# A change to a kernel

A Trainium2 kernel in raw Bass. Each change is traced through the code before it is run; then its result is given, and at the end why.

## The inputs

From the reference program:

~~~python
D_MODEL = 1024
BATCH = 1
SEQ = 256
DEPTH = 2
N_A_LAYERS = max(1, DEPTH // 2)
N_B_LAYERS = DEPTH - N_A_LAYERS
A_HEADS = D_MODEL // 128
A_HEAD_DIM = 64
A_V_DIM = 2 * A_HEAD_DIM
A_QK_WIDTH = A_HEADS * 2 * A_HEAD_DIM
A_V_WIDTH = A_HEADS * A_V_DIM
LAMBDA_INIT_BASE = 0.8
LAMBDA_INIT_AMP = 0.6
LAMBDA_INIT_RATE = 0.3
ROPE_THETA = 500000.0
ROT_DIM = A_HEAD_DIM // 4
B_HEADS = D_MODEL // 64
B_HEAD_DIM = 64
B_WIDTH = B_HEADS * B_HEAD_DIM
D_FF = -(-8 * D_MODEL // (3 * 256)) * 256
Q_BLOCK = 128
EPS = 1e-6
DEPTH_2 = 1
GRID_W = 64
CTX_LEN = 256
N_HEADS_M = 4
D_MLSTM = 1024
HEAD_DIM_M = D_MLSTM // N_HEADS_M
MLSTM_CHUNK = 128
CONV_W = 3
N_GROUPS_S = 4
D_SGU = 1024
GROUP_DIM_S = D_SGU // N_GROUPS_S
SGU_CHUNK = 128
D_FF_2 = 2816
N_MOD = 9
POS_BASE = 10000.0
F_BIAS_LO = 3.0
F_BIAS_HI = 6.0
PROJ_SIZES = (D_MLSTM, D_MLSTM, D_MLSTM, 4 * N_HEADS_M, D_MLSTM, D_SGU, D_SGU, D_MODEL, D_MODEL)
N_STATE_PIECES = 4
D_PROJ = sum(PROJ_SIZES)
def setup_inputs(seed=0):
    out = dict(first_inputs(seed))
    for name, value in second_inputs(seed + 1).items():
        if name != "x":
            out[name + "_2"] = value
    return out
def setup_inputs(seed=0):
    import zlib
    import numpy as np
    out = dict(_drawn_inputs(seed))
    spreads = {}
    factors = {'a_lambda_q2': 28.426,
     'a_subln_g': 2.877,
     'kv_norm_g': 15.724,
     'ffn_post_g': 3.616,
     'ctx_2': 8.0,
     'c_ctx_2': 5.57,
     'b_ada_2': 8.0,
     'g_ffn1_2': 8.0,
     'g_mix_2': 8.0,
     'b_gates_2': 2.862,
     'conv_qk_w_2': 64.0,
     'conv_qk_b_2': 64.0,
     'g_head_2': 64.0,
     'g_sgu_2': 8.0,
     'b_s_2': 8.0,
     'g_ffn2_2': 8.0}
    for name, (base, spread) in spreads.items():
        noise = np.random.default_rng([zlib.crc32(name.encode()), seed]).standard_normal(out[name].shape)
        drawn = base * np.exp(spread * noise) if base else spread * noise
        out[name] = __import__('jax').numpy.asarray(drawn.astype(out[name].dtype))
    for name, factor in factors.items():
        out[name] = (out[name] * factor).astype(out[name].dtype)
    return out
~~~

## The kernel

This version passes the check below. Parts that the changes do not touch are left out, as marked.

~~~python
import numpy as np
import concourse.bass as bass
from concourse import mybir
from contextlib import ExitStack
F32 = mybir.dt.float32
F32R = mybir.dt.float32r
ALU = mybir.AluOpType
ACT = mybir.ActivationFunctionType
AX = mybir.AxisListType.X
P = 128
D = 1024
T = 256
DFF = 2816
NF = DFF // P
NRAW = 5
# ... lines 16 to 24 left out
VEC = {}
# ... lines 26 to 28 left out
    VEC[_n] = (_r, _k)
# ... lines 30 to 34 left out
NV = 232
# ... lines 36 to 69 left out
def positions():
    t = np.arange(T)
    r, col = (t // 64).astype(np.float32), (t % 64).astype(np.float32)
# ... lines 73 to 79 left out
    def up(self, *what):
        self.n += self.by
        self.value[what] = self.n
        return self.sem, self.by
    def at(self, *what):
        return self.sem, self.value[what] if self.known else 1
# ... lines 86 to 88 left out
    def then_inc(self, sem, n):
        return self
NOTHING = Nothing()
class Engine:
    def __init__(self, e=None):
        self.e, self.seen = e, {}
    def wait_ge(self, sem, v):
        if self.seen.get(id(sem), 0) < v:
            self.seen[id(sem)] = v
            if self.e is not None:
                self.e.wait_ge(sem, v)
    def dma(self, dst, src):
        return NOTHING if self.e is None else self.e.dma_start(dst, src)
    def mm(self, o, l, r, start, stop, skip=False):
        return NOTHING if self.e is None else self.e.matmul(o, l, r, start=start, stop=stop, skip_group_check=skip)
    def tr(self, o, i, ident):
        return NOTHING if self.e is None else self.e.transpose(o, i, ident)
    def act(self, o, i, fn, bias=0.0, scale=1.0, acc=None):
        if self.e is None:
            return NOTHING
        if acc is None:
            return self.e.activation(o, i, fn, bias=bias, scale=scale)
        return self.e.activation(o, i, fn, bias=bias, scale=scale, accum_out=acc)
    def tt(self, o, a, b, f):
        return NOTHING if self.e is None else self.e.tensor_tensor(o, a, b, f)
# ... lines 114 to 121 left out
    def dot(self, o, junk, a, b):
        return NOTHING if self.e is None else self.e.tensor_tensor_reduce(junk, a, b, 1.0, 0.0, ALU.mult, ALU.add, o)
# ... lines 124 to 143 left out
def program(nc, I, out):
    ctx = ExitStack()
    with ctx:
        base = (nc.sbuf_base + 63) // 64 * 64
        limit = nc.sbuf_usable_end
        def at(name, shape, off, dt=F32):
            n = 1
            for s in shape[1:]:
                n *= s
            assert off + 4 * n <= limit, (name, off + 4 * n - limit)
            return nc.alloc_sbuf_tensor_at(name, list(shape), dt, offset=off)
# ... lines 155 to 166 left out
        fixed = Region(base)
        RAW = [fixed(f"raw{i}", [P, 2048]) for i in range(NRAW)]
        WH = [fixed(f"wh{i}", [P, 1024], F32R) for i in range(NHL)]
        WL = [at(f"wl{i}", [P, 2048], base + 8192 * i, F32R) for i in range(NRAW)]
        X = fixed("X", [P, 2, D])
        CG = fixed("CG", [P, NV])
        MODS = fixed("MODS", [P, 72, 2])
# ... lines 174 to 178 left out
        fixed.o += 2 * 8 * T * 4 + 256
        AB = fixed("AB", [P, 40])
# ... lines 181 to 192 stand in the diff
        HTH = f_("HTH", [P, NF, T], F32R)
        HTL = f_("HTL", [P, NF, T], F32R)
# ... lines 195 to 200 left out
        VA = a_("VA", [P, 2, D])
# ... lines 202 to 205 left out
        c_ = Region(r1)
# ... lines 207 to 213 left out
        r2 = c_.o
        HCH = c_("HCH", [P, 8, T], F32R)
# ... lines 216 to 221 stand in the diff
        w_ = Region(at0, at0 + 2048)
# ... lines 223 to 227 left out
        LI = k_("LI", [P, 2, 8])
        LF = k_("LF", [P, 2, 8])
# ... lines 230 to 236 stand in the diff
        mkT = m_("mkT", [P, 8, T])
        mk = m_("mk", [P, 2, D])
        mv = m_("mv", [P, 2, 4, 257])
        Hm = m_("Hm", [P, 2, D])
        DE = [m_(f"DE{i}", [P, 4, P]) for i in range(2)]
# ... lines 242 to 244 left out
        NUM = [n_(f"NUM{i}", [P, 257]) for i in range(6)]
# ... lines 246 to 249 left out
        VV = at("VV", [P, 2, D], r2)
# ... lines 251 to 260 left out
        def signal(name, by=1):
# ... lines 262 to 280 stand in the diff
        def col(name, k=0):
            o, _ = VEC[name]
# ... lines 283 to 295 left out
        def hidden_ready(name, h0=0):
# ... lines 297 to 314 left out
        A_TICKS, B_TICKS, U_TICKS, H_TICKS = ticks(4, 3), ticks(8, 3), ticks(4, 2), ticks(4, 3)
# ... lines 316 to 319 left out
        ctx_groups = ((0, 8), (8, 16), (16, 22))
# ... lines 321 to 327 stand in the diff
        cosb = GB[:, 0:T].unsqueeze(1).to_broadcast([P, 2, T])
        sinb = GB[:, T:2 * T].unsqueeze(1).to_broadcast([P, 2, T])
        def const(v):
            return lambda k: v
# ... lines 332 to 338 stand in the diff
                for sig, what in frees:
# ... lines 340 to 354 left out
            def look_ahead(depth=2):
                k = ready_pieces[0]
                held = sum(PIECES[j][3] for j in range(pieces[0], min(k, len(PIECES))))
                g = ready_subs[0] + 1 - NHL
# ... lines 359 to 365 stand in the diff
                j, a, b, _ = SUBS[g]
                return WL[j % NRAW][:, a:b]
            def piece(src, nk, nn, split=True):
                j = pieces[0]
                pieces[0] += 1
                n = nk * nn
                cuts = [] if not split else [(0, n // 2), (n // 2, n)] if n > 1024 else [(0, n)]
                gs = list(range(subs[0], subs[0] + len(cuts)))
                subs[0] += len(cuts)
                if j == len(PIECES):
                    PIECES.append((src, nk, nn, split, gs))
                    SUBS.extend([j, a, b, 0] for a, b in cuts)
                while split and ready_pieces[0] <= j and ready_pieces[0] < len(PIECES):
                    present()
                    own_first[0] = False
                return j, gs
# ... lines 382 to 411 left out
            def moving(key, wt, row, n, kts, o, XH, XL, nk, ready):
                _, gs = piece(wsrc(wt, row + kts[0], len(kts), n, 512), len(kts), 512)
                last = kts[-1] == nk - 1
# ... lines 415 to 418 left out
            def sums(key, gs, order, kts, o, XH, XL, nk, ready):
                per = len(kts) // len(gs)
                last = kts[-1] == nk - 1
# ... lines 422 to 473 left out
            def gate_row(name, half, v, who):
                o = take(name, half)
                pe.wait_ge(*v_out.at("mods", 2 * v + half))
                for z in range(4):
                    c = 8 * v + 4 * half + z
                    m = pe.tr(o[:, z * P:z * P + P], MODS[:, c, who:who + 1].to_broadcast([P, P]), con("id"))
                m.then_inc(*p_small.up(name, half))
                give((name, half), a_out, name, "g", half)
# ... lines 482 to 497 left out
            def gates(name, XH, XL, ready, tm):
# ... lines 499 to 576 left out
            def attention_b(p, phase):
# ... lines 578 to 586 left out
                for hd in (2 * p, 2 * p + 1):
                    S, P_ = SA[2 * hd % 8], SA[2 * hd % 8 + 1]
                    if phase == 1:
                        o = ps("bs", hd)
                        pe.wait_ge(*v_att.at("bm", hd))
# ... lines 592 to 597 left out
                if phase == 2:
# ... lines 599 to 602 left out
                    for hd, a, S, v in pair:
                        pe.wait_ge(*v_att.at("bw", hd))
# ... lines 605 to 614 left out
            def norm_steps(*want):
                look_ahead(3)
                own_first[0] = True
                yield None
                own_first[0] = False
                yield want
            def block1_ffn(layer):
                n = f"f{layer}"
# ... lines 623 to 631 stand in the diff
                    o = [take(n, "tr", kp) for kp in range(4)]
# ... lines 633 to 714 left out
            def spatial():
# ... lines 716 to 722 left out
                pe.wait_ge(*d_bs.at("bs"))
                pe.tr(o[:, 0:4], BSR[:, :], C[0:4, 0:4]).then_inc(*p_small.up("bs"))
                give(("bs4",), v_small, "bs")
                yield
                for t in range(2):
                    for g2 in range(2):
                        o = take("sg", t, g2)
                        pe.wait_ge(*a_small.at("ws"))
# ... lines 731 to 740 left out
            def main():
                yield None
                look_ahead()
                pe.wait_ge(*d_id.at())
                to_halves("h0", blocks_of(OA), lambda t, k: v_norm.at("n0", t))
                yield None
                values = rows("av", wqkv, 2048, head("h0"), tail("h0"), 8, half_ready("h0"), lambda t, n0: (a_out, "av", t, n0))
                tick = iter(A_TICKS)
                for q, step in enumerate(A_STEPS):
# ... lines 750 to 756 left out
                                attention_a(p, phase)
# ... lines 758 to 771 stand in the diff
                for i in range(4):
                    stationary(("bk", i), I["kv_w"], 256 * i, head("hk"), tail("hk"), half_ready("hk"))
                    give(("bk", i), a_out, "bk", i)
                    yield 0
                for q, _ in enumerate(rows("bv", I["kv_w"], 1024, head("hk"), tail("hk"), 8, half_ready("hk"),
                                           lambda t, n0: (a_out, "bv", t, n0))):
# ... lines 778 to 784 stand in the diff
                    if step == "t":
# ... lines 786 to 788 left out
                    else:
                        stationary(("bq", step), I["b_w_q"][0], 256 * step, head("hq"), tail("hq"), half_ready("hq"))
                        give(("bq", step), a_out, "bq", step)
# ... lines 792 to 798 stand in the diff
                to_halves("hm", blocks_of(Hm), normed_ready("nm"), shifted=True)
                yield "gap", 1
# ... lines 801 to 814 left out
                side = rows("vv", win, 5136, head("hm"), tail("hm"), 8, half_ready("hm"), lambda t, n0: (a_out, "vv", t, n0))
# ... lines 816 to 837 left out
                sp = spatial()
# ... lines 839 to 846 left out
                gb = rows("lb", I["w_branch_b_2"][0], 0, head("hb"), tail("hb"), 8, half_ready("hb"),
# ... lines 848 to 868 left out
            def columns(n):
                o = take("col", n)
                pe.wait_ge(*d_cst.at())
                pe.wait_ge(*a_small.at("ada", n))
                for z in range(4):
# ... lines 874 to 880 stand in the diff
                    if half == 1 and n == 16:
                        booked["l", "g", 0] = piece(wsrc(I["w_ffn2_in_2"][0], 0, 8, 0, 256), 8, 256)
# ... lines 883 to 886 left out
                    raw = RAW[j % NRAW][:, :].rearrange("p (k n) -> p k n", k=4)
                    pe.wait_ge(*landed[j % NRAW].at(j))
                    pe.wait_ge(*a_small.at("cT"))
# ... lines 890 to 892 left out
                    m.then_inc(*ada_mm.up(j))
                    look_ahead()
# ... lines 895 to 910 stand in the diff
                yield 0
                for h0, h1 in ctx_groups:
# ... lines 913 to 922 stand in the diff
                    yield from rows(n + "d", I["w_ffn1_out_2"][0], 0, HCH, HCL, h1 - h0, hidden_ready(n, h0),
                                    lambda t, n0: (v_out, n + "d", t, n0), h0)
                yield 0
                to_halves("c2", blocks_of(YC), normed_ready("c2"), shifted=True)
                yield 0
                yield from gates("cg", head("c2"), tail("c2"), half_ready("c2"), FT[0])
                crows = lambda i: FT[i % 2][:, :]
                yield from conv_feats("cc", 1024, head("c2"), tail("c2"), half_ready("c2"), crows)
                to_rows("cc", 3, crows(3))
                yield 0
                yield from rows("cv", win, 2048, head("c2"), tail("c2"), 8, half_ready("c2"), lambda t, n0: (a_out, "cv", t, n0))
                for s in range(2):
                    for tick in U_TICKS:
                        for u, phase in tick:
                            if phase == 1:
                                d = u // 2
# ... lines 939 to 948 stand in the diff
                if own_first[0]:
                    LATE.add(len(steps))
            def ada_columns():
                if ada_open[0]:
                    next(streams["k"])
                    own_ops_first()
# ... lines 955 to 974 stand in the diff
                own_ops_first()
                steps.append("c")
            def filled(n):
# ... lines 978 to 984 stand in the diff
                if own_first[0]:
                    LATE.add(len(steps))
# ... lines 987 to 992 stand in the diff
                        ada_columns()
                if want is None:
                    continue
# ... lines 996 to 1003 stand in the diff
                    for _ in range(want[1]):
                        if own_first[0]:
                            LATE.add(len(steps))
# ... lines 1007 to 1018 stand in the diff
                        HELD.add(len(steps) - 1)
                elif want == 0 or want[0] == "side":
                    zeros += 1
                    rest_steps[0] = max(0, rest_steps[0] - 1)
                    last = until[want[1]] if want != 0 else 0
# ... lines 1024 to 1031 left out
                        if rest_steps[0] == 0:
                            ctx_step()
# ... lines 1034 to 1039 stand in the diff
            def split_due(step):
                while turn[0] < len(SUBS) and SUBS[turn[0]][3] <= step:
# ... lines 1042 to 1046 left out
                    act.wait_ge(*landed[j % NRAW].at(j))
                    act.act(WH[g % NHL][:, 0:b - a], RAW[j % NRAW][:, a:b], ACT.Copy).then_inc(*cast.up(g))
# ... lines 1049 to 1061 left out
            def to_shifted(name, scale, shift, temps):
                for kp in range(4):
                    tm, o = temps[kp % 2], ps(name, "tr", kp)
                    act.wait_ge(*turned.at(name, kp))
                    if kp >= 2:
                        act.wait_ge(*v_half.at(name, kp - 2))
# ... lines 1068 to 1079 left out
            def rows_out(name, dst):
                def evict(t, n0):
                    row_end(name, t, n0)
                    act.act(dst[:, t, n0:n0 + 512], ps(name, t, n0)[:, :], ACT.Copy).then_inc(*a_out.up(name, t, n0))
                return evict
            def value_rows(name, V):
                def evict(t, n0):
                    row_end(name, t, n0)
                    act.act(V[:, t, n0 // 256:n0 // 256 + 2, 0:256],
                            ps(name, t, n0)[:, :].rearrange("p (h d) -> p h d", h=2), ACT.Copy).then_inc(
                        *a_out.up(name, t, n0))
                return evict
            def square_rows(name):
                def evict(t, n0):
                    c = t + n0 // 256
                    row_end(name, t, n0)
                    if n0:
                        act.wait_ge(*a_norm.at(name, "sq", t, 0))
                    act.act(MT[t][:, :], ps(name, t, n0)[:, :], ACT.Square, acc=AB[:, 34 + c:35 + c]).then_inc(
                        *a_norm.up(name, "sq", t, n0))
# ... lines 1100 to 1113 left out
            def gate_row(name, half, G, factor):
                act.wait_ge(*p_small.at(name, half))
                act.act(G[:, 512 * half:512 * half + 512], ps(name, half)[:, :], ACT.Copy, 0.0, factor).then_inc(
                    *a_out.up(name, "g", half))
# ... lines 1118 to 1139 left out
            def gates(name):
# ... lines 1141 to 1182 left out
                        act.act(TA[h % 2][:, 0:384], ps("at", h)[:, 0:384], ACT.Copy).then_inc(*a_att.up("ta", h))
# ... lines 1184 to 1207 left out
                        act.act(S[:, :], ps("bs", hd)[:, 0:384], ACT.Exp).then_inc(*a_att.up("ba", hd))
# ... lines 1209 to 1268 left out
                act.act(WST[:, :, :].rearrange("p g t -> p (g t)"), ps("ws")[:, :], ACT.Copy).then_inc(
                    *a_small.up("ws"))
# ... lines 1271 to 1306 left out
            def main():
# ... lines 1308 to 1319 left out
                values, tick = rows(8, rows_out("av", VA)), iter(A_TICKS)
# ... lines 1321 to 1386 left out
                side = rows(8, rows_out("vv", VV))
# ... lines 1388 to 1414 left out
                sp = spatial()
# ... lines 1416 to 1428 left out
                gb = rows(8, nothing)
# ... lines 1430 to 1446 left out
                act.wait_ge(*g_out.at("ld", "x", 0))
                act.act(YF[:, 0, :], X[:, 0, :], ACT.Square, acc=small(S_MAIN, 1)).then_inc(*a_norm.up("end", "sq", 0))
                yield
                act.wait_ge(*g_out.at("ld", "x", 1))
# ... lines 1451 to 1459 left out
                act.wait_ge(*a_norm.at("end", 1))
# ... lines 1461 to 1473 stand in the diff
                evict(16)
# ... lines 1475 to 1486 stand in the diff
                to_shifted("c1", mod_scale(1), mod_shift(0, 1), FT)
                yield
# ... lines 1489 to 1498 stand in the diff
                    yield from rows(h1 - h0, nothing)
                yield from normed("c2", XC, YC, small(S_CTX, 16), v_out.at("d16d", "x", 1), g_out.at("d16d", "x", 1))
# ... lines 1501 to 1508 left out
                for s in range(2):
                    for tick in U_TICKS:
# ... lines 1511 to 1518 left out
                                    scaled(f"cu{s}", d, scan_tile(s, d), h, cv, FT[h % 2])
# ... lines 1520 to 1526 stand in the diff
                    split_due(i)
# ... lines 1528 to 1532 left out
        def vector_program(dve):
            turn, held_rest = [0], REST_LAST[:1]
            def split_due(step):
                while turn[0] < len(SUBS) and SUBS[turn[0]][3] <= step and turn[0] not in held_rest:
# ... lines 1537 to 1540 left out
                    dve.tt(WL[j % NRAW][:, a:b], RAW[j % NRAW][:, a:b], WH[g % NHL][:, 0:b - a].bitcast(F32),
                           ALU.subtract).then_inc(*rest.up(g))
            def next_after(i):
                i.then_inc(*link.up())
                dve.wait_ge(*link.here())
# ... lines 1546 to 1607 left out
            def gated(name, G, gname, x, temps):
                def evict(t, n0):
                    row_end(name, t, n0)
                    dve.wait_ge(*a_out.at(gname, "g", n0 // 512))
                    if n0:
                        dve.wait_ge(*(v_out.at(name, "x0", t) if (name, t) == ("lo", 1) else g_out.at(name, "x", t)))
                    tm, xs = temps[t][:, :], x[:, t, n0:n0 + 512]
                    dve.tt(tm, ps(name, t, n0)[:, :], G[:, n0:n0 + 512], ALU.mult).then_inc(*v_out.up(name, t, n0))
                    if n0:
                        dve.wait_ge(*v_out.at(name, t, n0))
                        dve.tt(xs, xs, tm, ALU.add).then_inc(*v_out.up(name, "x", t))
# ... lines 1619 to 1642 left out
            def scaled_rows(name, gb, M):
                def evict(t, n0):
                    row_end(name, t, n0)
                    dve.wait_ge(*d_gb.at(gb))
                    dve.wait_ge(*a_norm.at(name, "sq", t, n0))
                    dve.tt(M[:, t, n0:n0 + 512], ps(name, t, n0)[:, :], GB[:, n0:n0 + 512], ALU.mult).then_inc(
                        *v_norm.up(name, "mg", t, n0))
                    if name == "f1d" and n0 == 0:
                        dve.wait_ge(*d_pos.at("pos"))
                        dve.tt(X[:, t, :], X[:, t, :], POS[:, t, :], ALU.add).then_inc(*v_norm.up("pos", t))
                        dve.wait_ge(*v_norm.at("pos", t))
# ... lines 1654 to 1795 left out
                        dve.stt(P_[:, :], ps("bs", hd)[:, 0:384], 0.0, S[:, :], ALU.max, ALU.add).then_inc(
                            *v_att.up("bp", hd))
# ... lines 1798 to 1807 left out
                    dve.ts(SA[2 * hd % 8][:, :].bitcast(I32), ps("bs", hd)[:, 0:384].bitcast(I32), 0x7FFFFFFF,
                           ALU.bitwise_and).then_inc(*v_att.up("b0", hd))
# ... lines 1810 to 1826 left out
            def scan_head(s, h, phase):
                for d in range(2):
                    t = scan_tile(s, d)
                    gb, n4 = GS[:, 5 if d else 10, :], 2 * (h % 3) + d
                    N = NUM[n4]
                    if phase == 0:
                        E = DE[d][:, h, :]
# ... lines 1834 to 1947 left out
            def main():
# ... lines 1949 to 2033 left out
                side = rows(8, nothing)
# ... lines 2035 to 2061 left out
                sp = spatial()
# ... lines 2063 to 2069 left out
                gb = rows(8, branch_b)
# ... lines 2071 to 2082 left out
                evict = gated("lo", GB, "g5", X, MT)
# ... lines 2084 to 2096 left out
                evict = gated("ld", GB, "gl", X, MT)
# ... lines 2098 to 2103 left out
                dve.wait_ge(*d_gf.at("gf"))
# ... lines 2105 to 2116 left out
                dve.wait_ge(*g_out.at("ld", "x", 1))
                dve.stt(YF[:, 1, 0:512], X[:, 1, 0:512], small(S_MAIN + 10, 1), XC[:, 0, 0:512], ALU.mult, ALU.mult
                        ).then_inc(*v_norm.up("end", 1, 0))
            def total_of(n):
                parts = ps("col", n)[:, :].rearrange("p (z g w) -> p z w g", z=4, g=4)[:, :, 0:2, :]
                total = small(S_MOD, 8).rearrange("p (z w) -> p z w", z=4)
                b0 = VEC["b_ada_2"][0] + 4 * n
                if n > 0:
                    dve.wait_ge(*v_out.at("mods", n - 1))
                dve.wait_ge(*ada_mm.at("col", n))
                next_after(dve.red(total, parts, ALU.add))
                dve.wait_ge(*d_vec.at("vec"))
# ... lines 2129 to 2135 stand in the diff
                yield
                yield
                yield
# ... lines 2139 to 2147 stand in the diff
                yield
# ... lines 2149 to 2151 left out
                for h0, h1 in ctx_groups:
                    n = f"d{h0}"
                    if h0 == 16:
                        dve.wait_ge(*d_wg.at("wg"))
# ... lines 2156 to 2165 left out
                dve.wait_ge(*g_out.at("d16d", "x", 1))
# ... lines 2167 to 2175 left out
                for s in range(2):
                    for tick in U_TICKS:
                        for u, phase in tick:
                            if phase == 1:
                                d = u // 2
# ... lines 2181 to 2187 stand in the diff
                    split_due(i)
# ... lines 2189 to 2193 left out
        def gpsimd_program(pool):
# ... lines 2195 to 2203 left out
            def hidden(name, temps, H, L, pairs, h0):
                for c in pairs:
# ... lines 2206 to 2208 left out
                    pool.tt(L[:, k:k + 2, :], two(temps[c % 2][:, :]), H[:, k:k + 2, :].bitcast(F32), ALU.subtract
                            ).then_inc(*g_out.up(name, "hl", c))
                    yield
            def gated(name, x, temps):
                def evict(t, n0):
                    if n0 == 0:
                        xs = x[:, t, 0:512]
                        pool.wait_ge(*v_out.at(name, t, 0))
                        pool.tt(xs, xs, temps[t][:, :], ALU.add).then_inc(*g_out.up(name, "x", t))
                return evict
            def conv_scale():
                for i in range(4):
                    dst = mqT[:, 2 * i:2 * i + 2, :].rearrange("p k t -> p (k t)")
                    pool.wait_ge(*a_out.at("cq", i))
                    pool.ts(dst, dst, 0.0625, ALU.mult).then_inc(*g_out.up("cq", i))
# ... lines 2224 to 2259 left out
            def main():
# ... lines 2261 to 2318 left out
                sp = spatial()
# ... lines 2320 to 2327 left out
                gb = rows(8, nothing)
# ... lines 2329 to 2335 left out
                evict = gated("lo", X, MT)
# ... lines 2337 to 2341 left out
                pool.dma(XC[:, 0, :], I["g_final_2"].partition_broadcast(P)).then_inc(*d_gf.up("gf"))
# ... lines 2343 to 2345 left out
                evict = gated("ld", X, MT)
# ... lines 2347 to 2356 left out
            def ada():
# ... lines 2358 to 2366 stand in the diff
            def context():
                yield
                yield
                for h0, h1 in ctx_groups:
                    n = f"d{h0}"
                    yield from hidden(n, FT, HCH, HCL, range(h0 // 2, h1 // 2), h0)
                    if h0 == 0:
                        for _ in range(2):
                            yield
                    yield from rows(h1 - h0, gated(n + "d", XC, FT))
                yield
                yield
                pool.wait_ge(*v_out.at("d16d", "x", 1))
                pool.mset(cv[:, :, :, 256:257], 1.0)
                pool.mset(MST[:, :], 0.0).then_inc(*g_small.up("mst"))
                for _ in range(6):
                    yield
                for _ in range(4):
                    yield
                yield
                for _ in rows(8, nothing):
                    yield
                for s in range(2):
                    for tick in U_TICKS:
                        yield
# ... lines 2392 to 2398 stand in the diff
            sp.dma(X[:, :, :], I["x"][0].rearrange("(t p) d -> p t d", p=P)).then_inc(*d_x.up("x"))
            for j, (src, nk, nn, split, _) in enumerate(PIECES):
                if j >= NRAW:
# ... lines 2402 to 2407 stand in the diff
                    *landed[j % NRAW].up(j))
                if j == 1:
                    sp.dma(LV[:, :], I["vec"][:, NV:NV + 256]).then_inc(*d_lam.up("lam"))
                    sp.dma(C[:, P:CK], I["cst"][:, P:CK]).then_inc(*d_cst.up())
            for t, q in ((0, 0), (0, 1), (1, 0)):
                z = slice(512 * q, 512 * q + 512)
                sp.wait_ge(*v_norm.at("end", t, q))
                sp.dma(out[0, t * P:t * P + P, z], YF[:, t, z]).then_inc(*d_out.up(t, q))
            sp.wait_ge(d_out.sem, 64)
        for _ in range(2):
# ... lines 2418 to 2441 left out
            gpsimd_program(Engine(eng))
# ... lines 2443 to 2449 stand in the diff
def kernel(**inputs):
# ... lines 2451 to 2455 left out
    arrays, args = {}, {}
    for name in _INS:
        arrays[name] = _np.ascontiguousarray(inputs[name])
# ... lines 2459 to 2464 stand in the diff
        args[name] = nc.dram_tensor(f"in_{name}_dram", a.shape, _mybir.dt.from_np(a.dtype), kind="ExternalInput").ap()
# ... lines 2466 to 2469 left out
~~~

## The check

Each version is built for the chip and then run in the instruction-level simulator with its race detector on. The run must end, and the outputs must be finite and agree with the reference within bounds. A version can fail by a data race, a semaphore race, a deadlock, NaN or inf, wrong values, a read of memory that it has not written, or a refusal by the build. The simulator fills memory that was never written with NaN and refuses most reads of bytes that still belong to an earlier tile.

## Change 1, to the kernel above

~~~diff
--- before.py
+++ after.py
@@ -181,12 +181,12 @@
         C = fixed("C", [P, CK])
         SM = fixed("SM", [P, 208])
         MT = [fixed(f"MT{i}", [P, 512]) for i in range(2)]
+        CBX = at("CBX", [P, D], fixed.o)
         FT = [fixed(f"FT{i}", [P, 512]) for i in range(2)]
-        at0 = fixed.o
-        AT = fixed("AT", [P, 512])
         GB = fixed("GB", [P, D])
         cT = fixed("cT", [P, 8, 32])
         SG = [fixed(f"SG{i}", [P, 512]) for i in range(2)]
+        JUNK = nc.alloc_sbuf_tensor_at("JUNK", [P, D], mybir.dt.bfloat16, offset=fixed.o - 2048)
         r0 = fixed.o
         r1 = r0 + 45 * 1024 + 544
         f_ = Region(r0 + 288, r1)
@@ -216,6 +216,10 @@
         HCL = c_("HCL", [P, 8, T], F32R)
         YC = at("YC", [P, 2, D], r2)
         GC = c_("GC", [P, D])
+        top = c_.o
+        at0 = c_.o
+        AT = c_("AT", [P, 512])
+        CB = at("CB", [P, D], at0)
         k_ = Region(r2)
         ckv = k_("ckv", [P, 2, D])
         cv = k_("cv", [P, 2, 4, 257])
@@ -230,7 +234,7 @@
         GS = k_("GS", [P, 12, 16])
         rT = k_("rT", [8, T])
         MST = k_("MST", [P, 24])
-        assert k_.o <= c_.o
+        assert k_.o <= top
         CS = at("CS", [P, 2, 8, 257], r1)
         m_ = Region(r0, r1)
         mqT = m_("mqT", [P, 8, T])
@@ -262,19 +266,20 @@
             every.append(Signal(ctx.enter_context(nc.semaphore(f"s_{name}")), by))
             return every[-1]
         landed = [signal(f"landed{i}", 16) for i in range(NRAW)]
-        d_x, d_id, d_cst, d_vec, d_lam, d_gb, d_ctx, d_bg, d_wg, d_pos, d_ws, d_bs, d_gf, d_out = (
-            signal(n, 16) for n in ("x", "id", "cst", "vec", "lam", "gb", "ctx", "bg", "wg", "pos", "ws", "bs",
-                                    "gf", "out"))
+        d_x, d_id, d_cst, d_vec, d_lam, d_gb, d_cb, d_cbx, d_ctx, d_bg, d_wg, d_pos, d_ws, d_bs, d_gf, d_out = (
+            signal(n, 16) for n in ("x", "id", "cst", "vec", "lam", "gb", "cb", "cbx", "ctx", "bg", "wg", "pos", "ws",
+                                    "bs", "gf", "out"))
         consumed, tile0, ada_mm, turned, scored, scanned, p_small = (
             signal(n) for n in ("consumed", "tile0", "ada_mm", "turned", "scored", "scanned", "p_small"))
         cast, a_turned, a_out, a_norm, a_att, a_scan, a_small = (
             signal(n) for n in ("cast", "a_turned", "a_out", "a_norm", "a_att", "a_scan", "a_small"))
-        rest, v_half, v_out, v_norm, v_att, v_scan, v_small, link = (
-            signal(n) for n in ("rest", "v_half", "v_out", "v_norm", "v_att", "v_scan", "v_small", "link"))
+        rest, dotted, dotted_x, v_half, v_out, v_norm, v_att, v_scan, v_small, link = (
+            signal(n) for n in ("rest", "dotted", "dotted_x", "v_half", "v_out", "v_norm", "v_att", "v_scan", "v_small", "link"))
         g_out, g_norm, g_att, g_small = (
             signal(n) for n in ("g_out", "g_norm", "g_att", "g_small"))
         PIECES, SUBS, BANK, GROUP, ORDER, LATE, HELD = [], [], {}, {}, [], set(), set()
         CONV_FIRST, REST_LAST = set(), []
+        WIDE = {}
         def con(name):
             o, w = CC[name]
             return C[:, o:o + w]
@@ -321,7 +326,7 @@
         wqkv, win = I["a_w_qkv"][0], I["w_in_2"][0]
         GATE_PE = (9, 15)
         BOTH = (("d0", "g", 0), ("e", "g", 0), ("cq", 0), ("l", "g", 0))
-        ADA_AT = ((7, 14, 20), (8, 15))
+        WIDE_ROUNDS, BOTH_TO = range(4, 16), 10
         SIDE = [0, 1, 0, 0, 0, 0, 0, 1, 1, 0, 0, 0, 0, 0]
         I32 = mybir.dt.int32
         SWAP = list(range(8, 16)) + list(range(8)) + list(range(16, 32))
@@ -332,7 +337,7 @@
         def tensor_program(pe):
             free = [(i, ()) for i in range(8)]
             pieces, subs, ready_pieces, ready_subs = [0], [0], [0], [0]
-            used, booked = set(), {}
+            used, booked, undotted = set(), {}, set()
             steps = []
             def take(*key):
                 b, frees = free.pop(0)
@@ -359,7 +364,7 @@
                 while k < len(PIECES) and not PIECES[k][3]:
                     k += 1
                 j = k - NRAW
-                loading = j < pieces[0]
+                loading = j < pieces[0] and j not in undotted
                 if held < depth and (g < 0 or g in used) and loading:
                     present()
             def rest_half(g):
@@ -623,9 +628,11 @@
                 to_halves(n, blocks_of(YF), normed_ready("n" + n))
                 yield "gap", 1
                 for q, _ in enumerate(hidden(n, I["ffn_w_gate_up"][layer], head(n), tail(n), half_ready(n), range(11))):
-                    yield "ada" if q in ADA_AT[layer] else 0 if layer else ("side", "gates")
+                    wide_due[0] = int(q in (2, 4) or q > 4 and q % 4 < 3) if layer == 0 else 1
+                    yield 0 if layer else ("side", "gates")
                 for q, _ in enumerate(rows(n + "d", I["ffn_w_down"][layer], 0, HTH, HTL, NF, hidden_ready(n))):
-                    yield "ctx" if layer and q == 3 else "ada" if q == 5 else 0
+                    wide_due[0] = int(q < 11) if layer == 0 else int(q < 2)
+                    yield "ctx" if layer and q == 3 else 0
                 yield from norm_steps("gap", 2)
             def block2_ffn(n, w_in, w_out, first):
                 if not first:
@@ -758,14 +765,14 @@
                     else:
                         stationary(("aqk", step), wqkv, 256 * step, head("h0"), tail("h0"), half_ready("h0"))
                         give(("aqk", step), a_out, "aqk", step)
-                    yield ("ada+fill" if q == 15 else "held fill" if q == 16 else "ctx") if q in (14, 15, 16) else None if step == "t" else ("side", "d0")
+                    yield ("fill" if q == 15 else "held fill" if q == 16 else "ctx") if q in (14, 15, 16) else None if step == "t" else ("side", "d0")
                 own_first[0] = False
-                yield "gap+ada", 1
+                yield "gap", 1
                 to_halves("ha", blocks_of(OA), lambda t, k: (a_norm if t else v_norm).at("oa", t, k))
                 yield "gap", 1
                 for q, _ in enumerate(rows("aw", I["a_w_o"][0], 0, head("ha"), tail("ha"), 8, half_ready("ha"))):
                     yield 0
-                yield from norm_steps("gap+ada", 2)
+                yield from norm_steps("gap", 2)
                 yield from block1_ffn(0)
                 to_halves("hk", blocks_of(OA), normed_ready("n1"))
                 yield "gap", 1
@@ -778,7 +785,7 @@
                     yield None
                     own_first[0] = held[0] = q == 2
                 own_first[0] = True
-                yield "ada"
+                yield "fill"
                 own_first[0] = False
                 tick = iter(B_TICKS)
                 for step, then in zip(B_STEPS, B_STEPS[1:] + (0,)):
@@ -792,7 +799,7 @@
                         yield 0
                 yield "gap", 1
                 yield from rows("bw", I["b_w_o"][0], 0, head("ho"), tail("ho"), 8, half_ready("ho"))
-                yield from norm_steps("gap+ada", 2)
+                yield from norm_steps("gap", 2)
                 yield from block1_ffn(1)
                 yield from block2_ffn("e", I["w_ffn1_in_2"][0], I["w_ffn1_out_2"][0], True)
                 yield from norm_steps("gap", 2)
@@ -874,7 +881,7 @@
                     m = pe.tr(o[:, z * P:z * P + P], AT[:, z * P:z * P + P], con("id"))
                 m.then_inc(*ada_mm.up("col", n))
                 give(("col", n), v_out, "mods", n)
-            ada_count, ada_open, own_first, held = [0], [False], [False], [False]
+            ada_count, ada_open, own_first, held, wide_due = [0], [False], [False], [False], [0]
             def products(n):
                 o = take("ada", n)
                 for half in range(2):
@@ -895,16 +902,27 @@
                 GROUP["ada", n] = j
                 give(("ada", n), a_small, "ada", n)
             def ada():
-                for n in range(18):
+                for n in (0, 1, 2, 3, 16, 17):
                     yield from products(n)
                     yield 0
                     if n > 15:
                         columns(n)
                         yield 0
             def ada_turns():
-                for n in range(16):
+                for n in range(4):
                     columns(n)
                     yield 0
+            def wide():
+                yield 0
+                yield 0
+                for n in WIDE_ROUNDS:
+                    for half in range(2):
+                        at = 512 * (n - 4) + 256 * half
+                        WIDE[n, half], _ = piece(I["w_adaT"][at:at + 256, :].rearrange("(z p) k -> p z k", p=P), 2, D,
+                                                 False)
+                        undotted.add(WIDE[n, half])
+                        yield 0
+                        yield 0
             def ctx_main():
                 yield 0
                 to_halves("c1", blocks_of(YC), normed_ready("c1"), shifted=True)
@@ -913,10 +931,9 @@
                     n = f"d{h0}"
                     for q, _ in enumerate(hidden(n, I["w_ffn1_in_2"][0], head("c1"), tail("c1"), half_ready("c1"),
                                                  range(h0 // 2, h1 // 2))):
-                        if h0 == 0 and q == 7:
-                            gate_row("gc", 0, 2, 1)
                         yield 0
                     if h0 == 0:
+                        gate_row("gc", 0, 2, 1)
                         yield 0
                         gate_row("gc", 1, 2, 1)
                         yield 0
@@ -939,10 +956,11 @@
                                 for h in (2 * (u % 2), 2 * (u % 2) + 1):
                                     update(f"cu{s}", d, scan_tile(s, d), h, ckv, FT[h % 2])
                         yield 0
-            streams = {"m": main(), "c": ctx_main(), "a": ada(), "k": ada_turns()}
+            streams = {"m": main(), "c": ctx_main(), "a": ada(), "k": ada_turns(), "w": wide()}
             light = {0: 1, 1: 1, 10: 1, 11: 1, 38: 2, 39: 1, **{q: 1 for q in range(40, 46)}, 50: 1,
                      **{q: 1 for q in range(55, 65)}}
-            needs = {1: 4, 8: 5, 10: 6, 28: 10}
+            needs = {1: 4, 10: 5, 11: 6, 12: 10}
+            wide_at = [0]
             until = {"d0": 2, "gates": 12, "conv": 51, "end": 65}
             ctx_at, rest_steps, due = [0], [0], [0]
             def own_ops_first():
@@ -955,20 +973,31 @@
                     steps.append("k")
                     ada_open[0] = False
                     ada_count[0] += 1
+            def wide_steps(n):
+                for _ in range(n):
+                    next(streams["w"])
+                    wide_at[0] += 1
+                    steps.append("w")
+                    if wide_at[0] % 2 == 0:
+                        undotted.clear()
+            def rounds_done():
+                return ada_count[0] if ada_count[0] < 4 else 4 + max(0, wide_at[0] - 2) // 4
             def ada_step():
                 ada_columns()
-                if ada_count[0] < 16:
+                if ada_count[0] < 4:
                     next(streams["a"])
                     own_ops_first()
                     steps.append("a")
                     ada_open[0], due[0] = True, int(zeros < 12)
             def ctx_step():
                 at = ctx_at[0]
-                if ada_count[0] + ada_open[0] < needs.get(at, 0):
+                if ada_count[0] + ada_open[0] < min(4, needs.get(at, 0)):
                     ada_step()
                     return
-                if ada_count[0] < needs.get(at, 0):
+                if ada_count[0] < min(4, needs.get(at, 0)):
                     ada_columns()
+                if rounds_done() < needs.get(at, 0):
+                    return
                 ctx_at[0] += 1
                 rest_steps[0] = light.get(at, 0)
                 next(streams["c"])
@@ -978,7 +1007,7 @@
                 goal = pieces[0] + n
                 while pieces[0] < goal and ctx_at[0] < 55 and ctx_at[0] not in light:
                     ctx_step()
-                if pieces[0] < goal:
+                if pieces[0] < goal and ada_count[0] < 4:
                     ada_step()
             zeros = 0
             for want in streams["m"]:
@@ -987,6 +1016,8 @@
                     if held[0]:
                         HELD.add(len(steps))
                 steps.append("m")
+                wide_steps(wide_due[0])
+                wide_due[0] = 0
                 if want == 0 or want is not None and want[0] == "side":
                     due[0] -= 1
                     if due[0] < 0:
@@ -996,8 +1027,6 @@
                 if want == "drain":
                     while ctx_at[0] < 65:
                         ctx_step()
-                elif want == "ada":
-                    ada_step()
                 elif want == "ctx":
                     ctx_step()
                 elif want != 0 and want[0] == "last":
@@ -1007,12 +1036,6 @@
                             HELD.add(len(steps))
                         next(streams["a"])
                         steps.append("a")
-                elif want != 0 and want[0] == "gap+ada":
-                    filled(want[1])
-                    ada_step()
-                elif want == "ada+fill":
-                    ada_step()
-                    filled(1)
                 elif want in ("fill", "held fill"):
                     filled(1)
                     if want != "fill":
@@ -1034,6 +1057,7 @@
                 else:
                     filled(want[1])
             steps.append("m")
+            assert wide_at[0] == 2 + 4 * len(WIDE_ROUNDS), wide_at
             ORDER[:] = steps
         def scalar_program(act):
             turn = [0]
@@ -1461,13 +1485,13 @@
                 act.dma(out[0, P:2 * P, 512:1024], YF[:, 1, 512:1024]).then_inc(*d_out.up(1, 1))
                 yield
             def ada():
-                def evict(n):
+                def evict(n, last=None):
                     act.wait_ge(*ada_mm.at(GROUP.get(("ada", n), 0)))
-                    if n > 0:
-                        act.wait_ge(*ada_mm.at("col", n - 1))
+                    if last is not None:
+                        act.wait_ge(*ada_mm.at("col", last))
                     act.act(AT[:, :], ps("ada", n)[:, :], ACT.Copy).then_inc(*a_small.up("ada", n))
-                for n in range(16):
-                    evict(n)
+                for n in range(4):
+                    evict(n, n - 1 if n else None)
                     yield
                 act.wait_ge(*p_small.at("mg", "z"))
                 act.wait_ge(*v_small.at("mg", "t"))
@@ -1475,12 +1499,22 @@
                 yield
                 yield
                 yield
-                evict(17)
+                evict(17, 16)
                 yield
                 yield
             def ada_turns():
-                for n in range(16):
-                    yield
+                for n in range(4):
+                    yield
+            def wide():
+                yield
+                act.wait_ge(*d_cb.at("cb"))
+                act.act(CB[:, :], CB[:, :], ACT.Silu).then_inc(*a_small.up("cb"))
+                act.wait_ge(*d_cbx.at("cbx"))
+                act.act(CBX[:, :], CBX[:, :], ACT.Silu).then_inc(*a_small.up("cbx"))
+                yield
+                for _ in WIDE_ROUNDS:
+                    for _ in range(4):
+                        yield
             def context():
                 yield from normed("c1", XC, YC, small(S_CTX, 16), d_ctx.at("ctx"))
                 act.wait_ge(*v_norm.at("abc1"))
@@ -1489,10 +1523,9 @@
                 for h0, h1 in ctx_groups:
                     n = f"d{h0}"
                     for q, _ in enumerate(hidden(n, SG[1], FT, HCH, range(h0 // 2, h1 // 2), h0)):
-                        if h0 == 0 and q == 7:
-                            gate_row("gc", 0, GC, 0.5)
                         yield
                     if h0 == 0:
+                        gate_row("gc", 0, GC, 0.5)
                         yield
                         gate_row("gc", 1, GC, 0.5)
                         yield
@@ -1520,7 +1553,7 @@
                         yield
             act.dma(CG[:, :], I["vec"][:, 0:NV]).then_inc(*d_vec.up("vec"))
             act.dma(C[:, 0:P], I["cst"][:, 0:P]).then_inc(*d_id.up())
-            streams = {"m": main(), "c": context(), "a": ada(), "k": ada_turns()}
+            streams = {"m": main(), "c": context(), "a": ada(), "k": ada_turns(), "w": wide()}
             ended = []
             for i, s in enumerate(ORDER):
                 if i not in LATE:
@@ -2129,7 +2162,7 @@
                 dve.tt(MODS[:, 4 * n:4 * n + 4, :], total, CG[:, b0:b0 + 4].unsqueeze(2).to_broadcast([P, 4, 2]),
                        ALU.add).then_inc(*v_out.up("mods", n))
             def ada():
-                for n in range(16):
+                for n in range(4):
                     yield
                 yield
                 total_of(16)
@@ -2139,9 +2172,36 @@
                 total_of(17)
                 yield
             def ada_turns():
-                for n in range(16):
+                for n in range(4):
                     total_of(n)
                     yield
+            def wide():
+                yield
+                yield
+                dve.wait_ge(*a_small.at("cb"))
+                dve.wait_ge(*a_small.at("cbx"))
+                for n in WIDE_ROUNDS:
+                    who = 2 if n < BOTH_TO else 1
+                    for half in range(2):
+                        j = WIDE.get((n, half), 0)
+                        for z in range(2):
+                            q, raw = 4 * n + 2 * half + z, RAW[j % NRAW][:, D * z:D * z + D]
+                            if z == 0:
+                                dve.wait_ge(*landed[j % NRAW].at(j))
+                            if who == 2:
+                                if q > 4 * WIDE_ROUNDS[0]:
+                                    dve.wait_ge(*dotted_x.at(q - 1))
+                                dve.dot(MODS[:, q, 1:2], JUNK[:, :], raw, CBX[:, :]).then_inc(*dotted_x.up(q))
+                            m = dve.dot(MODS[:, q, 0:1], raw, raw, CB[:, :])
+                            if z == 1:
+                                m.then_inc(*dotted.up(j))
+                            if z == 1 and half == 1:
+                                b0 = VEC["b_ada_2"][0] + 4 * n
+                                dve.wait_ge(*dotted.at(j))
+                                dve.tt(MODS[:, 4 * n:4 * n + 4, 0:who], MODS[:, 4 * n:4 * n + 4, 0:who],
+                                       CG[:, b0:b0 + 4].unsqueeze(2).to_broadcast([P, 4, who]), ALU.add).then_inc(
+                                    *v_out.up("mods", n))
+                            yield
             def context():
                 dve.wait_ge(*d_ctx.at("ctx"))
                 normed("c1", XC, YC, S_CTX)
@@ -2181,7 +2241,7 @@
                                 for h in (2 * (u % 2), 2 * (u % 2) + 1):
                                     update(f"cu{s}", d, scan_tile(s, d), h, s == 0)
                         yield
-            streams = {"m": main(), "c": context(), "a": ada(), "k": ada_turns()}
+            streams = {"m": main(), "c": context(), "a": ada(), "k": ada_turns(), "w": wide()}
             ended = []
             for i, s in enumerate(ORDER):
                 if i not in LATE and i not in CONV_FIRST:
@@ -2358,9 +2418,19 @@
                 for n in range(22):
                     yield
             def ada_turns():
-                for n in range(15):
-                    yield
-                pool.wait_ge(*ada_mm.at("col", 15))
+                for n in range(3):
+                    yield
+                pool.wait_ge(*ada_mm.at("col", 3))
+                pool.dma(CB[:, :], I["c_2"][0].partition_broadcast(P)).then_inc(*d_cb.up("cb"))
+                yield
+            def wide():
+                pool.wait_ge(*g_out.at("d0", "hl", 2))
+                pool.wait_ge(*g_out.at("d0", "hl", 3))
+                pool.dma(CBX[:, :], I["c_ctx_2"].partition_broadcast(P)).then_inc(*d_cbx.up("cbx"))
+                yield
+                for _ in range(4 * len(WIDE_ROUNDS)):
+                    yield
+                pool.wait_ge(*v_out.at("mods", 15))
                 pool.dma(BG[:, :], I["b_gates_2"][0].partition_broadcast(P)).then_inc(*d_bg.up("bg"))
                 pool.dma(WG[:, :, :], win[:, 3072:3088].rearrange("(k p) n -> p k n", p=P)).then_inc(*d_wg.up("wg"))
                 yield
@@ -2392,7 +2462,7 @@
             pool.mset(cT[:, :, :], 0.0).then_inc(*g_small.up("cT"))
             pool.wait_ge(*d_x.at("x"))
             pool.dma(GB[:, 0:2 * T], I["cst"][:, CK:CW]).then_inc(*d_gb.up("rot"))
-            streams = {"m": main(), "c": context(), "a": ada(), "k": ada_turns()}
+            streams = {"m": main(), "c": context(), "a": ada(), "k": ada_turns(), "w": wide()}
             ended = [s for s in ORDER if next(streams[s], "end") == "end"]
             assert ended == ["m"], ended
         def sync_program(sp):
@@ -2402,6 +2472,8 @@
                     _, _, _, was_split, gs = PIECES[j - NRAW]
                     if was_split:
                         sp.wait_ge(*consumed.at(gs[-1]))
+                    elif j - NRAW in WIDE.values():
+                        sp.wait_ge(*dotted.at(j - NRAW))
                     else:
                         sp.wait_ge(*ada_mm.at(j - NRAW))
                 sp.dma(RAW[j % NRAW][:, 0:nk * nn].rearrange("p (k n) -> p k n", k=nk), src).then_inc(
@@ -2443,7 +2515,7 @@
 _INS = [
     "x", "a_w_qkv", "a_w_o",
     "kv_w", "b_w_q", "b_w_o", "mix_post_g", "ffn_post_g", "ffn_w_gate_up", "ffn_w_down",
-    "ctx_2", "w_ada_2", "w_ffn1_in_2", "w_ffn1_out_2", "w_in_2",
+    "c_2", "c_ctx_2", "ctx_2", "w_ada_2", "w_ffn1_in_2", "w_ffn1_out_2", "w_in_2",
     "b_gates_2", "g_sgu_2", "w_s_2", "b_s_2", "w_branch_a_2",
     "w_branch_b_2", "w_out_2", "w_ffn2_in_2", "w_ffn2_out_2", "g_final_2",
 ]
@@ -2459,6 +2531,7 @@
     arrays["cst"] = constants()
     arrays["pos"] = positions()
     arrays["vec"] = vectors(inputs)
+    arrays["w_adaT"] = _np.ascontiguousarray(_np.asarray(inputs["w_ada_2"])[0, :, 2048:8192].T)
     ins = {}
     for name, a in arrays.items():
         ins[f"in_{name}_dram"] = a
~~~

### Trace

1. Hunks in order.
 - Layout: CBX [P,1024] F32 is laid over FT[0..1]. AT moves from `fixed` to the end of `c_`, with CB [P,1024] at AT's offset. JUNK bf16 [P,1024] is laid over SG[1]. The `k_` bound becomes `top`.
 - Signals d_cb, d_cbx, dotted and dotted_x are added, and a dict WIDE.
 - Tensor: `undotted` gates look_ahead. `wide_due` replaces the "ada" wants. `ada` covers rounds 0-3, 16, 17, and `wide` covers rounds 4-15. `gate_row("gc",0)` moves one step later, and `needs` changes.
 - Scalar, vector and gpsimd each gain a `wide` stream.
 - Sync waits on `dotted` for wide pieces.
 - Host: c_2, c_ctx_2 and w_adaT are added.

2. Do the stream lengths agree? Tensor `wide` yields 2 + 12·2·2 = 50. Scalar gives 1+1+48, vector 2+48, gpsimd 1+48+1. All are 50, so no stream ends early and `ended == ["m"]` is not disturbed by "w".

3. Does `assert wide_at[0] == 2 + 4 * len(WIDE_ROUNDS)` hold? Hidden over range(11) yields two steps per pair, as the old `q == 7` over four pairs shows, so q is 0..21. Layer 0 hidden: q=2, 4, then 5..21 without 7, 11, 15, 19, giving 2+13 = 15. Layer 0 down: `q < 11` gives 11 if `rows` with 22 k-tiles yields at least 11 (six groups of up to four, two column halves: 12). Layer 1: 22+2 = 24. The sum 15+11+24 is 50, which meets the assert.

4. Index and value check. w_adaT is rows 2048..8191 of the transposed weight. `at = 512*(n-4)+256*half` with `(z p) k -> p z k` puts feature 512n+256half+128z+p on partition p. The result goes to `MODS[:, q]` with q = 4n+2half+z, and 128q+p is the same feature. First q=16, last q=63. Each row is 1024 long against silu(c) on all partitions. Column 0 is c_2, and column 1 is c_ctx_2, matching `gate_row("gc", ..., 1)`. For n≥10 only column 0 is written. The context visibly uses vectors 0, 1 and 2, and its second modulation fits within rounds 6-9. The bias add covers `0:who`. The values agree.

5. Can gpsimd block on itself at its first "w"? It waits `g_out.at("d0","hl",3)`, which its context stream issues at context index 9. Index 0 goes with a `("side", "d0")` want. Then come "ctx" (1), "fill" (2), "held fill" (3), "gap" 1 (4), "gap" 1 (5), `norm_steps("gap", 2)` (6, 7), and the gap in block1_ffn(0) (8), if each step takes one piece; the first `("side", "gates")` want of that layer gives index 9. A step that takes none makes `filled` run another. The first "w" follows q=2 of that layer, after index 9. The wait is therefore behind its increment.

6. Is CBX safe over FT? Waiting on hl 2 and 3 covers the last reads of both temps, since gpsimd's subtraction reads the temp after the H half exists. Context indices 10 and 11 write GC, not FT. Index 12 (d0d, which writes FT through `gated`) needs `rounds_done() >= 10`. That is wide_at ≥ 26, exactly the layer 0 total. Rounds 4..9 are the ones with who=2, so every CBX read is earlier on the Vector queue than the FT write. That queue is strict FIFO by the Trainium skill's PSUM page, and Vector's own wait `dotted.at(j)` before round 9's bias add covers those reads.

7. Can `filled` spin now that ctx_step may return without progress? Its loop stops at 10 and 11 because both are in `light`. At 12 it needs ten rounds. The next `filled` after index 11 is the gap in `norm_steps` after layer 0's down rows, when 26 wide steps are done. It proceeds.

8. Is JUNK safe over SG[1]? The first JUNK write follows `a_small.at("cbx")`, hence the hl waits, hence the last d0 read of SG[1]. Successive JUNK writes wait `dotted_x.at(q - 1)`; at q=16 the guard `q > 16` skips, and at q=17 it waits q=16. The next printed SG[1] user is the d8 hidden on ScalarE, at index 16 or later. Its weights load more than five pieces after round 9's, so the sync wait on `dotted` for that slot precedes them, and the q=39 JUNK write is older than that increment. Whether layer 0's hidden uses SG[1] is in lines left out; the context being given SG[1] alone suggests not.

9. RAW slots. The dots read RAW, and the second overwrites it in place with the same pattern. Only z=1 increments `dotted`. Does that cover z=0, and the MODS columns read by the bias add? The instructions are in one FIFO and each increment fires on completion. The bias add itself waits `dotted.at(j)`, which answers the skill's VectorE warning that consecutive operations do not make a read-after-write safe. Sync then waits `dotted.at(j - NRAW)` before the reload. A split piece is not presented early while the piece five before it is in `undotted`; odd wide steps set it and even ones clear it, after Vector's z=1.

10. CB over AT: gpsimd waits `ada_mm.at("col", 3)`, the last transpose of AT in rounds 0-3. ScalarE waits d_cb and d_cbx before Silu, and Vector waits both results. BG/WG overwrite CB after `v_out.at("mods", 15)`, which follows the last dot. Round 16's AT write follows the "mg" waits, well past that. CB runs 2048 bytes beyond AT; the sum to `limit` cannot be formed, and `at` asserts it.

11. Vector waits d_wg at h0=16, context index 28 (12-15 rows, 16-23 hidden, 24-27 rows). WG is loaded at wide step 50, after Vector's own mods 15. If index 28 preceded step 50, Vector would wait on itself. Visible context steps between layer 0 and layer 1's second down step are 12, 13 (gap), 14 (gap), 15 (fill), 16 (gap), 17, 18 (gap), 19 (gap): eight. The lines of the B phase left out could add some, but nothing printed reaches 28. Layer 1's "ctx" is at q=3, after step 50. This is the thinnest place, open only through unseen lines.

12. Operand legality. All dot operands are SBUF from partition 0, with a [P,1] F32 accumulator. JUNK as a bf16 elementwise output is a new dtype, with the sum kept in MODS F32. The Trainium skill does not say that a narrow SBUF output is refused. c_ctx_2 is broadcast without an index, which fits a flat vector; its shape is not printed.

13. Weighing: no printed line gives a certain fault. The riskiest new access is JUNK and CBX over live buffers, closed by `pool.wait_ge(*g_out.at("d0", "hl", 3))` and `needs` 12:10. Remaining risks, in order: the d_wg wait order, a builder complaint over the bf16 output, and space. The forecast is that it passes.

Verdict before the run: it passes the check (chance of passing: 75 in 100).

### Result

The version passed the check. It also gave the right result on a Trainium2 chip.

## Why change 1 passed

A near version failed with a data race:

~~~text
RaceCondition: Single-core race (core 0)
WRITE(JUNK_91) without proper synchronization with prior op WRITE(JUNK_91) which is DVE instruction #337, but this WRITE is only synchronized with DVE instructions through #336.
Prior Instruction I-15197 : DVE TENSOR_TENSOR_REDUCE wait:S[s_landed3]>=128 out=[dt.bfloat16@JUNK_91_set:[[1024, 128], [1, 1024]], dt.float32@MODS_67_set+33:[[144, 128], [1, 1]]] in=[dt.float32@raw3_52_set:[[2048, 128], [1, 1024]], dt.float32@CBX_84_set:[[1024, 128], [1, 1024]], 0, 1] isa_opcode=174 verify=True op_name=TENSOR_TENSOR_REDUCE rd1_en=True subdim=0 shape=CustomDveShape.TTSS imm2=0.0 row=1 perf_max=0 stateful=False 
[cut]
~~~

From that version to this one (the hunks that bear on the fault; 4 others are left out):

~~~diff
--- before.py
+++ after.py
@@ -274,6 +274,6 @@
         cast, a_turned, a_out, a_norm, a_att, a_scan, a_small = (
             signal(n) for n in ("cast", "a_turned", "a_out", "a_norm", "a_att", "a_scan", "a_small"))
-        rest, dotted, v_half, v_out, v_norm, v_att, v_scan, v_small, link = (
-            signal(n) for n in ("rest", "dotted", "v_half", "v_out", "v_norm", "v_att", "v_scan", "v_small", "link"))
+        rest, dotted, dotted_x, v_half, v_out, v_norm, v_att, v_scan, v_small, link = (
+            signal(n) for n in ("rest", "dotted", "dotted_x", "v_half", "v_out", "v_norm", "v_att", "v_scan", "v_small", "link"))
         g_out, g_norm, g_att, g_small = (
             signal(n) for n in ("g_out", "g_norm", "g_att", "g_small"))
@@ -2187,5 +2190,7 @@
                                 dve.wait_ge(*landed[j % NRAW].at(j))
                             if who == 2:
-                                dve.dot(MODS[:, q, 1:2], JUNK[:, :], raw, CBX[:, :])
+                                if q > 4 * WIDE_ROUNDS[0]:
+                                    dve.wait_ge(*dotted_x.at(q - 1))
+                                dve.dot(MODS[:, q, 1:2], JUNK[:, :], raw, CBX[:, :]).then_inc(*dotted_x.up(q))
                             m = dve.dot(MODS[:, q, 0:1], raw, raw, CB[:, :])
                             if z == 1:
~~~

The easiest place to break is the scratch output of the context dots. For rounds 4 to 9, q runs from 16 to 39, and each of these 24 dots writes the whole of `JUNK[:, :]`. Being on one Vector queue is not counted by the checker as an order between two such writes; the message shows this for one pair.

This version keeps it right with `if q > 4 * WIDE_ROUNDS[0]:` and `dve.wait_ge(*dotted_x.at(q - 1))`, each dot raising `dotted_x.up(q)`. At q=16 no JUNK write precedes; from q=17 each write waits for the one before.

The near version had the bare `dve.dot(MODS[:, q, 1:2], JUNK[:, :], raw, CBX[:, :])`. Its message names the prior write, I-15197, with accumulator `MODS_67_set+33`. A MODS row holds 72·2 = 144 elements, so offset 33 is q=16, column 1. The later writer is cut off; it is likely q=17, synchronized only "through #336" while the prior write is #337.

Over SG[1], the first JUNK write follows the Silu of CBX, whose load follows `g_out.at("d0", "hl", 3)`. Four other hunks between the two versions are not printed; no message shows what they alone would cause (not run).

The trace in hindsight. Step 8 decided it: it takes q=16 as skipped by the guard and has q=17 wait for q=16, the very pair that the near version left open. Step 13 ranks the overlay of live buffers first instead and does not name the chain between JUNK writes.

The recounts hold: 15+11+24 = 50 wide steps, round 9 done at 26, last q 63.

Steps 3, 5, 8, 10 and 11 lean on left-out lines: the yields of `rows` and `hidden`, layer 0's use of SG[1], the place of BG and WG, and the context index in the B phase. The pass settles the d_wg order, the bf16 scratch output and the space for CB.

To carry over. When a change gives repeated Vector reductions one shared scratch output, check that each write waits on the completion of the previous one, even if nobody reads the scratch; the race detector does not take queue order for that.
